# A change to a kernel

A Trainium2 kernel in Tile. Each change is traced through the code before it is run; then its result is given, and at the end why.

## The inputs

From the reference program:

~~~python
D_MODEL = 1024
BATCH = 1
SEQ = 256
DEPTH = 2
CHUNK = 64
Q_BLOCK = 128
N_GROUPS = 4
GROUP_WIDTH = D_MODEL // N_GROUPS
D_MIX = N_GROUPS * GROUP_WIDTH
HEAD_DIM = 64
N_HEADS_G = GROUP_WIDTH // HEAD_DIM
DIFF_D = HEAD_DIM // 2
Q_LORA = 256
KV_LORA = 128
QK_NOPE = 64
QK_ROPE = 32
V_HEAD = HEAD_DIM
ROPE_THETA = 10000.0
IDX_HEADS = 8
IDX_DIM = 32
TOPK_MAX = 256
BAND_CHUNKS = 8
REL_CLIP = 128
D_FF = 2816
N_EXPERTS = 8
TOP_K = 2
D_FF_EXPERT = 3584
N_DENSE = (DEPTH + 1) // 2
N_MOE = DEPTH // 2
EPS = 1e-6
IN_LAYOUT = (
    ('a_q', N_HEADS_G * 2 * DIFF_D), ('a_k', N_HEADS_G * 2 * DIFF_D), ('a_v', N_HEADS_G * 2 * DIFF_D),
    ('b_qd', Q_LORA), ('b_kvd', KV_LORA), ('b_kr', QK_ROPE),
    ('c_q', GROUP_WIDTH), ('c_k', GROUP_WIDTH), ('c_v', GROUP_WIDTH),
    ('c_qi', IDX_HEADS * IDX_DIM), ('c_ki', IDX_DIM), ('c_wi', IDX_HEADS),
    ('d_q', GROUP_WIDTH), ('d_k', GROUP_WIDTH), ('d_v', GROUP_WIDTH),
)
_drawn_inputs = setup_inputs
def setup_inputs(seed: int = 0) -> dict:
    key = jax.random.key(seed)
    ks = jax.random.split(key, 24)
    h = N_HEADS_G
    def nrm(k, shape, fan_in, s=1.0):
        return jax.random.normal(k, shape, jnp.float32) * (s * fan_in ** -0.5)
    def gain(k, shape):
        return 1.0 + 0.1 * jax.random.normal(k, shape, jnp.float32)
    return {
        'x': jax.random.normal(ks[0], (BATCH, SEQ, D_MODEL), jnp.float32),
        'c': jax.random.normal(ks[1], (BATCH, D_MODEL), jnp.float32),
        'ada_w': nrm(ks[2], (DEPTH, D_MODEL, 6 * D_MODEL), D_MODEL, 0.5),
        'ada_b': 0.02 * jax.random.normal(ks[3], (DEPTH, 6 * D_MODEL), jnp.float32),
        'mix_norm_g': gain(ks[4], (DEPTH, D_MODEL)),
        'ffn_norm_g': gain(ks[5], (DEPTH, D_MODEL)),
        'w_in': nrm(ks[6], (DEPTH, D_MODEL, D_IN), D_MODEL),
        'w_out': nrm(ks[7], (DEPTH, D_MIX, D_MODEL), D_MIX),
        'diff_lambda': 0.1 * jax.random.normal(ks[8], (DEPTH, 4, DIFF_D), jnp.float32),
        'diff_norm_g': gain(ks[9], (DEPTH, 2 * DIFF_D)),
        'mla_q_norm_g': gain(ks[10], (DEPTH, Q_LORA)),
        'mla_kv_norm_g': gain(ks[11], (DEPTH, KV_LORA)),
        'mla_w_uq': nrm(ks[12], (DEPTH, Q_LORA, h * (QK_NOPE + QK_ROPE)), Q_LORA),
        'mla_w_ukv': nrm(ks[13], (DEPTH, KV_LORA, h * (QK_NOPE + V_HEAD)), KV_LORA),
        'band_rel_bias': 0.2 * jax.random.normal(ks[14], (DEPTH, h, 2 * REL_CLIP + 1), jnp.float32),
        'ffn_w1': nrm(ks[15], (N_DENSE, D_MODEL, D_FF), D_MODEL),
        'ffn_w3': nrm(ks[16], (N_DENSE, D_MODEL, D_FF), D_MODEL),
        'ffn_w2': nrm(ks[17], (N_DENSE, D_FF, D_MODEL), D_FF),
        'moe_router': nrm(ks[18], (N_MOE, D_MODEL, N_EXPERTS), D_MODEL),
        'moe_w1': nrm(ks[19], (N_MOE, N_EXPERTS, D_MODEL, D_FF_EXPERT), D_MODEL),
        'moe_w3': nrm(ks[20], (N_MOE, N_EXPERTS, D_MODEL, D_FF_EXPERT), D_MODEL),
        'moe_w2': nrm(ks[21], (N_MOE, N_EXPERTS, D_FF_EXPERT, D_MODEL), D_FF_EXPERT),
        'final_norm_g': gain(ks[22], (D_MODEL,)),
    }
def setup_inputs(seed=0):
    import zlib
    import numpy as np
    out = dict(_drawn_inputs(seed))
    spreads = {}
    factors = {'diff_lambda': 3.77, 'mla_q_norm_g': 8.0, 'mla_kv_norm_g': 3.902, 'band_rel_bias': 3.832}
    for name, (base, spread) in spreads.items():
        noise = np.random.default_rng([zlib.crc32(name.encode()), seed]).standard_normal(out[name].shape)
        drawn = base * np.exp(spread * noise) if base else spread * noise
        out[name] = __import__('jax').numpy.asarray(drawn.astype(out[name].dtype))
    for name, factor in factors.items():
        out[name] = (out[name] * factor).astype(out[name].dtype)
    return out
~~~

## The kernel

This version passes the check below. Parts that the changes do not touch are left out, as marked.

~~~python
import math
from contextlib import ExitStack
import numpy as np
import concourse.bass as bass
import concourse.tile as tile
from concourse import mybir
from concourse._compat import with_exitstack
F32 = mybir.dt.float32
F32R = mybir.dt.float32r
BF = mybir.dt.bfloat16
I32 = mybir.dt.int32
U32 = mybir.dt.uint32
AF = mybir.ActivationFunctionType
ALU = mybir.AluOpType
AX = mybir.AxisListType
PSUM = bass.MemoryType.PSUM
P = 128
T = 256
D = 1024
KC = 8
# ... lines 21 to 23 left out
NE = 8
# ... lines 25 to 27 left out
S_C, S_MG, S_FG, S_AB, S_QG, S_KG, S_DG, N_S = 0, 8, 24, 40, 136, 140, 142, 144
C_TRI, C_IOTA, C_ALIBI, C_MASK, C_ROPE, N_C = 0, 128, 256, 1280, 1536, 1792
@with_exitstack
def trunk(ctx, tc, I, out):
    nc = tc.nc
    pe, act, dve, pool = nc.tensor, nc.scalar, nc.vector, nc.gpsimd
    const = ctx.enter_context(tc.tile_pool(name="const", bufs=1))
    ring = ctx.enter_context(tc.tile_pool(name="ring", bufs=NRAW))
    half = ctx.enter_context(tc.tile_pool(name="half", bufs=NHALF))
    main = ctx.enter_context(tc.tile_pool(name="main", bufs=1))
    ps = ctx.enter_context(tc.tile_pool(name="ps", bufs=1, space=PSUM))
    def bank(tag):
        return ps.tile([P, 512], F32, name=tag, tag=tag, bufs={"pj": 4, "sc": 2, "tp": 2}[tag])
    act.preload_act_table_set("natural_log_exp_and_others")
    def load(src, a, b):
        raw = ring.tile([P, 2048], F32, name="raw")
        v = raw[:, :a * b].rearrange("p (a b) -> p a b", a=a)
        nc.sync.dma_start(v, src)
        return v
    class Split:
        def __init__(self, v, a, b):
            self.per = max(1, 1024 // b)
            self.parts = []
            for k in range(0, a, self.per):
                n = min(self.per, a - k)
                hi = half.tile([P, 1024], F32R, name="hi")[:, :n * b].rearrange("p (a b) -> p a b", a=n)
                lo = half.tile([P, 1024], F32R, name="lo")[:, :n * b].rearrange("p (a b) -> p a b", a=n)
                act.copy(hi, v[:, k:k + n])
                dve.tensor_sub(lo, v[:, k:k + n], hi.bitcast(F32))
                self.parts.append((hi, lo))
        def __call__(self, k, c0, c1):
            hi, lo = self.parts[k // self.per]
            return hi[:, k % self.per, c0:c1], lo[:, k % self.per, c0:c1]
    def load_split(src, a, b):
        return Split(load(src, a, b), a, b)
    def rows(w, r0, nk, c0, c1):
        return w[r0:r0 + nk * P, c0:c1].rearrange("(k p) n -> p k n", p=P)
    class Acc:
        def __init__(self, tag):
            self.t = bank(tag)
            self.first = True
        def mm(self, o, lhsT, rhs, stop=False):
            pe.matmul(o, lhsT, rhs, start=self.first, stop=stop, skip_group_check=True)
            self.first = False
        def mm3(self, o, s, m, stop=False):
            self.mm(o, s[0], m[0])
            self.mm(o, s[0], m[1])
            self.mm(o, s[1], m[0], stop)
    def put_split(hi, lo, src):
        act.copy(hi, src)
        dve.tensor_sub(lo, src, hi.bitcast(F32))
    sm = const.tile([P, N_S], F32)
    nc.sync.dma_start(sm, I["small"])
    ident = const.tile([P, P], F32)
    nc.sync.dma_start(ident, I["ident"])
    x_raw = load(I["x"].rearrange("b (t p) d -> p (b t) d", p=P), 2, D)
    cz = const.tile([P, KC, 64], F32)
    dve.memset(cz, 0.0)
    sg = const.tile([P, KC], F32)
    act.activation(sg, sm[:, S_C:S_C + 8], AF.Exp, scale=-1.0)
    dve.tensor_scalar_add(sg, sg, 1.0)
    dve.reciprocal(sg, sg)
    dve.tensor_mul(cz[:, :, 32], sm[:, S_C:S_C + 8], sg)
    epst = const.tile([P, 1], F32)
# ... lines 92 to 97 stand in the diff
    class Ada:
        def __init__(self, l, m0, m1):
            self.l, self.m0, self.m1 = l, m0, m1
            self.todo = [(m, kh) for m in range(m0, m1) for kh in range(2)]
            self.acc = None
        def step(self):
            l, m0, m1 = self.l, self.m0, self.m1
            first = self.acc is None
            if first:
                self.acc = bank("pj")
            m, kh = self.todo.pop(0)
            w = load(rows(I["ada_w"][l], kh * 512, 4, m * 512, m * 512 + 512), 4, 512)
            for r in range(4):
                pe.matmul(self.acc[32 * r:32 * r + 32, :], cz[:, kh * 4 + r, 32 - (m - m0):64 - (m - m0)],
                          w[:, r, :], start=first, stop=not self.todo, skip_group_check=True,
                          tile_position=(0, 32 * r))
# ... lines 114 to 116 left out
            e = main.tile([P, 512], F32, name="rs")
# ... lines 118 to 133 left out
    def mod(l, i):
        return mods[l].rearrange("p m j -> p (m j)")[:, 8 * i:8 * i + 8]
    xT = const.tile([P, KC, T], F32)
    for t in range(2):
        for g in range(2):
            b = bank("tp").rearrange("p (k f) -> p k f", k=4)
            for k in range(4):
                pe.transpose(b[:, k], x_raw[:, t, (4 * g + k) * P:(4 * g + k + 1) * P], ident)
            dve.tensor_copy(xT[:, 4 * g:4 * g + 4, t * P:(t + 1) * P], b)
    def rsqrt_bcast(o, ms, n, f=1.0):
        u = main.tile([P, 2 * T], F32, name="rs")
        y, w = u[:, :n], u[:, T:T + n]
# ... lines 146 to 171 stand in the diff
            t = main.tile([P, T], F32, name="hn_t", bufs=2) if dst is None else dst[:, k]
            dve.tensor_mul(t, xT[:, k], rstd)
            yield t
    def modulate(l, gcol, ish, isc, ts, keep=None):
        A = main.tile([P, 8], F32, name="modA", bufs=2)
        dve.scalar_tensor_tensor(A, mod(l, isc), 1.0, sm[:, gcol:gcol + 8], op0=ALU.add, op1=ALU.mult)
        B = mod(l, ish)
        hi = main.tile([P, KC, T], F32R, name="hnh") if keep is None else None
# ... lines 180 to 193 stand in the diff
    xn = list(scaled(st.rstd(), xn))
    first = Ada(0, 0, 4)
    while first.todo:
        first.step()
    C = {}
    def constants_in():
        cst = load(I["cst"].rearrange("p (a n) -> p a n", a=1), 1, N_C)[:, 0]
        alibi = const.tile([P, 4, T], BF)
        dve.tensor_copy(alibi.rearrange("p h s -> p (h s)"), cst[:, C_ALIBI:C_ALIBI + 1024])
        mask = const.tile([P, T], F32)
        dve.tensor_copy(mask, cst[:, C_MASK:C_MASK + T])
        rope = const.tile([P, T], F32)
# ... lines 206 to 208 left out
        iota = const.tile([P, P], F32)
# ... lines 210 to 213 left out
    def mixer(l, wk, ts):
# ... lines 215 to 240 left out
        oTh = main.tile([P, KC, T], F32R, name="oTh")
        oTl = main.tile([P, KC, T], F32R, name="oTl")
        def attend(g, qk, ncomp, bias, v, rowed=False, extra=None, coef=None, post=None):
            for qt in range(2):
                n = P * (qt + 1)
                off = P if qt == 0 else 0
                sums = wk.tile([P, 8], F32, name="sums", bufs=2)
                probs = [None] * ncomp
# ... lines 249 to 252 left out
                for banks in turns:
                    accs = []
                    for js in banks:
                        acc = Acc("sc")
# ... lines 257 to 260 left out
                    for i in range(len(banks[0])):
                        for (acc, s), js in zip(accs, banks):
                            qk(acc, s[:, i], qt, js[i], n)
                    for (acc, s), js in zip(accs, banks):
# ... lines 265 to 267 left out
                        for i, j in enumerate(js):
                            dve.tensor_tensor_reduce(pr[:, i], s[:, i], bias(qt, j, off, n), scale=-1.0, scalar=-LOWEST,
                                                     op0=ALU.add, op1=ALU.min, accum_out=nm[:, i:i + 1])
                        for i, j in enumerate(js):
                            act.activation(pr[:, i], pr[:, i], AF.Exp, scale=-1.0, bias=nm[:, i:i + 1],
                                           accum_out=sums[:, j:j + 1])
                            probs[j] = pr[:, i]
# ... lines 275 to 289 stand in the diff
                    for h in range(4):
                        pe.transpose(b[:, h], probs[h][:, sb * P:sb * P + P], ident)
# ... lines 292 to 317 stand in the diff
                acc.mm(o, q[r:r + 64, h // 2, qt * P:qt * P + P], k[r:r + 64, h // 2, :n], True)
            return f
        def pair(c0, names, scale=1.0):
            aq, ak = Acc("pj"), Acc("pj")
            project(c0, c0 + 512, 4, [(aq, half2(aq)[:, 0], "fm", 0), (aq, half2(aq)[:, 1], "fm", 128),
                                      (ak, half2(ak)[:, 0], "fm", 256), (ak, half2(ak)[:, 1], "fm", 384)])
            k = wk.tile([P, 2, T], F32, name=names[1])
# ... lines 325 to 328 left out
            act.activation(q, half2(aq), AF.Copy, scale=scale)
# ... lines 330 to 338 left out
        def masked(qt, j, off, n):
# ... lines 340 to 358 left out
        dg = wk.tile([P, 1], F32, name="dg")
        dve.tensor_scalar_mul(dg, sm[:, S_DG + l:S_DG + l + 1], 1.0 - lam_init)
        sk = Acc("pj")
        raw = ring.tile([P, 2048], F32, name="raw")[:, :KC * 72].rearrange("p (k n) -> p k n", k=KC)
        nc.sync.dma_start(raw[:, :, :40], rows(w_in, 0, KC, 2208, 2248))
        nc.sync.dma_start(raw[:, :, 40:], rows(w_in, 0, KC, 1152, 1184))
        for k0 in range(0, KC, 4):
            w2_ = []
            for n in ("hi", "lo"):
                w2_.append(half.tile([P, 1024], F32R, name=n)[:, :512].rearrange("p (k n) -> p k n", k=4))
# ... lines 369 to 387 left out
        def indexer():
            for qt in range(2):
# ... lines 390 to 403 left out
                for i in range(8):
                    m8 = wk.tile([P, 8], F32, name="m8", bufs=2)
# ... lines 406 to 410 left out
        def group_c():
            cq, ck = pair(1184, ("cq", "ck"), 0.125)
            def slopes(acc, s, qt, js, off, n):
                acc.mm(s, ident_b, alibi[:, js.start:4:js.step, off:off + n])
            return lambda: attend(2, qk64(cq, ck), 4, lambda qt, j, off, n: sel[qt], cv, rowed=True, extra=slopes)
        def group_d():
            dq, dk = pair(2248, ("dq", "dk"), 0.125)
            adv = Acc("pj")
            project(2760, 3016, 8, [(adv, half2(adv)[:, 0], "tm0", 0), (adv, half2(adv)[:, 1], "tm1", 0)])
            vd = v_out("vd", adv)
            return lambda: attend(3, qk64(dq, dk), 4, lambda qt, j, off, n: rel[:, j, off:off + n], vd, rowed=True)
        def group_b():
            va, aqd = mixed(512, "va")
            qd = wk.tile([P, 2, T], F32, name="qd")
            act.copy(qd, half2(aqd))
            ab = Acc("pj")
            project(1024, 1152, 8, [(ab, half2(ab)[:, 0], "fm", 0)])
            kvd = wk.tile([P, 1, T], F32, name="kvd")
            act.copy(kvd, half2(ab)[:, 0:1])
            qnh = wk.tile([P, 2, T], F32R, name="qnh")
            qnl = wk.tile([P, 2, T], F32R, name="qnl")
            kvh = wk.tile([P, 1, T], F32R, name="kvh")
            kvl = wk.tile([P, 1, T], F32R, name="kvl")
# ... lines 434 to 440 stand in the diff
                for k in range(nk):
# ... lines 442 to 447 stand in the diff
            for k in range(2):
                w4 = wq_raw[:, k].rearrange("p (h n) -> p h n", h=4)
                for (o0, o1), (s0, s1) in (((0, 96), (0, 96)), ((96, 112), (80, 96)), ((112, 128), (64, 80))):
                    put_split(uqh[:, k, :, o0:o1], uql[:, k, :, o0:o1], w4[:, :, s0:s1])
            ukv = load_split(I["mla_w_ukv"][l].rearrange("(k p) n -> p k n", p=P), 1, 512)
            qb = wk.tile([96, 4, T], F32, name="qb")
            kb = wk.tile([96, 4, T], F32, name="kb")
            def turn(dst, src, nh):
                t1, t2 = (wk.tile([P, 512], F32, name="rl", bufs=2).rearrange("p (h n) -> p h n", h=2) for _ in range(2))
                dve.tensor_mul(t1[64:96, :nh], src[64:96], rope[64:96, None, :].to_broadcast([32, nh, T]))
                dve.tensor_mul(t2[64:96, :nh], src[96:128], rope[96:128, None, :].to_broadcast([32, nh, T]))
                dve.tensor_add(dst, t1[64:96, :nh], t2[64:96, :nh])
# ... lines 460 to 462 left out
            for h0 in range(0, 4, 2):
                a = Acc("pj")
                for h in range(2):
                    for k in range(2):
                        a.mm3(half2(a)[:, h], (uqh[:, k, h0 + h], uql[:, k, h0 + h]), (qnh[:, k], qnl[:, k]), k == 1)
                act.copy(qb[:64, h0:h0 + 2], half2(a)[:64])
                turn(qb[64:96, h0:h0 + 2], half2(a), 2)
            for h0 in range(0, 4, 2):
                a = Acc("pj")
                for h in range(2):
                    a.mm3(half2(a)[:, h], ukv(0, (h0 + h) * P, (h0 + h) * P + P), (kvh[:, 0], kvl[:, 0]), True)
                act.copy(kb[:64, h0:h0 + 2], half2(a)[:64])
            a = Acc("pj")
            uv = tuple(u.rearrange("p (h n) -> p h n", h=4)[:, :, 64:] for u in ukv(0, 0, 512))
            for t in range(2):
                a.mm3(half2(a)[:, t].rearrange("p (h n) -> p h n", h=4),
                      (kvh[:, 0, t * P:t * P + P], kvl[:, 0, t * P:t * P + P]), uv, True)
# ... lines 480 to 512 stand in the diff
        return scaled(st.rstd())
    def mix_out(l, oTh, oTl, tags):
        accs = [Acc(t) for t in tags]
        ys = [accs[k // 2].t[:, (k % 2) * T:(k % 2) * T + T] for k in range(KC)]
        order = [1, 0, 3, 2]
        for i, g in enumerate(order):
            w = load_split(rows(I["w_out"][l], g * 256, 2, 0, D), 2, D)
            for k in range(2):
                for d in range(KC):
                    accs[d // 2].mm3(ys[d], w(k, d * P, d * P + P), (oTh[:, 2 * g + k], oTl[:, 2 * g + k]),
                                     i == 3 and k == 1)
        return add_gated(ys, mod(l, 2))
    def dense(l, wk, ts):
# ... lines 526 to 529 left out
        w1, w3, w2 = I["ffn_w1"][0], I["ffn_w3"][0], I["ffn_w2"][0]
        gs = {}
        def hidden(s):
# ... lines 533 to 536 left out
            for f in range(2):
                acc = Acc("pj")
# ... lines 539 to 542 left out
                s1, gg = u[:, :T], u[:, T:]
# ... lines 544 to 550 left out
        def down(s):
            c = load_split(rows(w2, s * 256, 2, 0, D), 2, D)
            for f in range(2):
                for d in range(KC):
                    accs[d // 2].mm3(ys[d], c(f, d * P, d * P + P), gs[s][f], s == nst - 1 and f == 1)
# ... lines 556 to 562 left out
    with tc.tile_pool(name="wk", bufs=1) as wk:
# ... lines 564 to 567 left out
        ts = mix_out(0, *o, ["pj"] * 4)
        fill(2)
        ts = dense(0, wk, ts)
        fill(2)
        o = mixer(1, wk, ts)
        fill(16)
        ts = mix_out(1, *o, ["pj"] * 4)
    moe(tc, I, out, dict(locals()))
# ... lines 576 to 583 stand in the diff
        nc.sync.dma_start(rt, I["router"])
        acc = mk.tile([P, 2, D], F32, name="acc")
        for t in range(2):
            for g in range(2):
                b = bank("tp").rearrange("p (k f) -> p k f", k=4)
                for k in range(4):
                    pe.transpose(b[:, k], xT[:, 4 * g + k, t * P:(t + 1) * P], ident)
                act.copy(acc[:, t, g * 512:g * 512 + 512], b.rearrange("p k f -> p (k f)"))
        gfr = mk.tile([P, D], F32, name="gfr")
        for g in range(2):
            b = bank("tp").rearrange("p (k f) -> p k f", k=4)
            for k in range(4):
                pe.transpose(b[:, k], mod(1, 5)[:, 4 * g + k:4 * g + k + 1].to_broadcast([P, P]), ident)
            act.copy(gfr[:, g * 512:g * 512 + 512], b.rearrange("p k f -> p (k f)"))
        hn = mk.tile([P, KC, T], F32, name="xh")
        modulate(1, S_FG + 8, 3, 4, ts, keep=hn)
        lg = bank("tp")[:, :T]
        for kh in range(2):
            for r in range(4):
                pe.matmul(lg[32 * r:32 * r + 32], rt[:, kh * 4 + r], hn[:, kh * 4 + r], start=(kh == 0), stop=(kh == 1),
                          skip_group_check=True, tile_position=(0, 32 * r))
# ... lines 605 to 612 left out
        hth = main.tile([P, 2, D], F32R, name="hnh")
        htl = main.tile([P, 2, D], F32R, name="hnl")
        for t in range(2):
            for g in range(2):
                b = bank("pj").rearrange("p (k f) -> p k f", k=4)
                for k in range(4):
                    pe.transpose(b[:, k], hn[:, 4 * g + k, t * P:(t + 1) * P], ident)
                put_split(hth[:, t, g * 512:g * 512 + 512], htl[:, t, g * 512:g * 512 + 512],
                          b.rearrange("p k f -> p (k f)"))
        m8 = mk.tile([P, 2, 8], F32, name="m8")
        ix = mk.tile([P, 2, 8], U32, name="ix")
        ixf = mk.tile([P, 2, 8], F32, name="ixf")
        for t in range(2):
            dve.max(m8[:, t], lo_[:, t])
            dve.max_index(ix[:, t], m8[:, t], lo_[:, t])
        dve.tensor_copy(ixf, ix)
        oh = mk.tile([P, 2, 2, NE], F32, name="oh")
# ... lines 630 to 646 stand in the diff
        pp = Acc("tp")
        pv = pp.t[:, :24].rearrange("p (t e) -> p t e", t=3)
        pp.mm(pv[:, 0], tri_b, Sb[:, 0], True)
        pp.mm(pv[:, 1], ones_b, Sb[:, 0])
        pp.mm(pv[:, 1], tri_b, Sb[:, 1], True)
        pp.mm(pv[:, 2], ones_b, Sb[:, 0])
        pp.mm(pv[:, 2], ones_b, Sb[:, 1], True)
        pos = mk.tile([P, 3, NE], F32, name="pos")
        dve.tensor_copy(pos, pv)
        most = mk.tile([P, 1], F32, name="most")
        dve.tensor_reduce(most, pos[:, 2], AX.X, ALU.max)
        most_i = mk.tile([P, 1], I32, name="most_i")
        dve.tensor_copy(most_i, most)
        XG = {}
        def gather(pr):
            hot = mk.tile([P, 2, 2, P], F32R, name="hot", bufs=2)
            for e in range(2):
                for t in range(2):
                    dve.tensor_scalar(hot[:, t, e], iota, pos[:, t, 2 * pr + e:2 * pr + e + 1],
                                      S[:, t, 2 * pr + e:2 * pr + e + 1], op0=ALU.is_equal, op1=ALU.mult)
            where, names = (main, ("oTh", "oTl")) if pr % 2 == 0 else (mk, ("xh", "xl"))
            xh, xl = (where.tile([P, KC, T], F32R, name=n).rearrange("p k (e s) -> p k e s", e=2) for n in names)
            for k in range(KC):
                a = Acc("tp")
                v = a.t.rearrange("p (i e s) -> p i e s", i=2, e=2)
                for i, src in enumerate((hth, htl)):
                    for t in range(2):
# ... lines 674 to 680 stand in the diff
                    pe.transpose(b[:, t * P:t * P + P], hot[:, t, e].bitcast(F32), ident)
                dve.tensor_copy(st[:, e], b)
# ... lines 683 to 701 stand in the diff
                with tc.issue_after(last.ins):
                    act.preload_act_table_set("natural_log_exp_and_others")
            g = mk.tile([P, 512], F32, name="mg", bufs=2)
            dve.tensor_mul(g, h3, s1)
            return g
        def turn(g):
            b = bank("tp").rearrange("p (j s) -> p j s", j=4)
            for j in range(4):
                pe.transpose(b[:, j], g[:, j * P:j * P + P], ident)
            gh = mk.tile([P, 4, P], F32R, name="mgh", bufs=2)
            gl = mk.tile([P, 4, P], F32R, name="mgl", bufs=2)
            put_split(gh, gl, b)
            return gh, gl
        def down(e, c, gh, gl):
            if c == 0:
# ... lines 717 to 723 stand in the diff
                        oe[n].mm3(oe[n].t, (gh[:, jj], gl[:, jj]), ww(j, n * 512, n * 512 + 512),
# ... lines 725 to 756 stand in the diff
                at = mk.tile([P, 1], F32, name="bat", bufs=2)
                dve.tensor_scalar_add(at, pos[:, t, e:e + 1], -float(P))
                dve.tensor_scalar(hot[:, t], iota, at, S[:, t, e:e + 1], op0=ALU.is_equal, op1=ALU.mult)
            st = mk.tile([P, 2, T], F32, name="st", bufs=2)[:, 0]
            b = bank("tp")[:, :T]
# ... lines 762 to 768 stand in the diff
                    for t in range(2):
                        a.mm(a.t[:, :P], src[:, t, k * P:k * P + P], hot[:, t], i == 1 and t == 1)
                dve.tensor_copy(x[:, k], a.t[:, :P])
            oe = [Acc("sc"), Acc("sc")]
            for c in range(NC):
                hs = []
# ... lines 775 to 781 stand in the diff
                s1 = mk.tile([P, 512], F32, name="ms1", bufs=2)
                act.activation(s1, hs[0], AF.Silu)
                g = mk.tile([P, 512], F32, name="mg", bufs=2)
                dve.tensor_mul(g, hs[1], s1)
                b = bank("tp").rearrange("p (j s) -> p j s", j=4)
                for j in range(4):
                    pe.transpose(b[:, j], g[:, j * P:j * P + P], ident)
# ... lines 789 to 811 stand in the diff
        for t in range(2):
            fo = ring.tile([P, 2048], F32, name="raw")
            sq, o = fo[:, :D], fo[:, D:]
            ss = mk.tile([P, 1], F32, name="fss", bufs=2)
            act.activation(sq, acc[:, t], AF.Square, accum_out=ss)
            v = mk.tile([P, 1], F32, name="fv", bufs=2)
            dve.tensor_scalar(v, ss, 1.0 / D, EPS, op0=ALU.mult, op1=ALU.add)
            y = mk.tile([P, 1], F32, name="fy", bufs=2)
            act.activation(y, v, AF.Ln)
            act.activation(y, y, AF.Exp, scale=-0.5)
            z = mk.tile([P, 1], F32, name="fz", bufs=2)
            dve.tensor_mul(z, v, y)
# ... lines 824 to 831 stand in the diff
    return (np.arange(P)[:, None] < 64) & (np.arange(T)[None, :] >= 192)
def constants():
    cst = np.zeros((P, N_C), np.float32)
    i = np.arange(P)
    cst[:, C_TRI:C_TRI + P] = i[:, None] < i[None, :]
    cst[:, C_IOTA:C_IOTA + P] = i[None, :]
# ... lines 838 to 857 left out
    offset = np.clip(np.arange(P)[:, None] + P - np.arange(T)[None, :], -128, 128) + 128
# ... lines 859 to 879 left out
~~~

## The check

Each version is built for the chip and then run in the instruction-level simulator with its race detector on. The run must end, and the outputs must be finite and agree with the reference within bounds. A version can fail by a data race, a semaphore race, a deadlock, NaN or inf, wrong values, a read of memory that it has not written, or a refusal by the build. The simulator fills memory that was never written with NaN and refuses most reads of bytes that still belong to an earlier tile. Tile gives a tile its slot at its first write; tiles of one tag take their slots in the order in which the code first writes them, while other ready work may be reordered; a deadlock over slots is found when the kernel is built. The race detector takes semaphore waits and drains, with what follows from them, as order. Queue order serves between TensorE's matmuls and transposes, except in the row-tile case below; on another engine it does not order a compute instruction's write after an earlier compute instruction's read, whatever the distance. It also counts as data races, when nothing orders them, two engines on one PSUM bank and 32-partition quadrant, reads included; two matmuls from different row tiles of one tiling mode into one bank and quadrant; and two Pool instructions in which different Q7 cores both read or both write the same 16 partitions, the cores being counted from each operand's start partition. A wait on an engine's compute instruction covers its earlier compute instructions. Most reads of SBUF or PSUM bytes last written under another tensor's name are refused, padding included.

## Change 1, to the kernel above

~~~diff
--- before.py
+++ after.py
@@ -92,6 +92,10 @@
     dve.memset(epst, EPS)
     ones_d = const.tile([P, P], F32)
     dve.memset(ones_d, 1.0 / D)
+    blocks = const.tile([P, P], F32)
+    dve.memset(blocks, 0.0)
+    for i in range(0, P, 64):
+        dve.memset(blocks[i:i + 64, i:i + 64], 1.0 / 64)
     ident_b = const.tile([P, P], BF)
     dve.tensor_copy(ident_b, ident)
     mods = {l: const.tile([P, 12, 4], F32, name=f"mods{l}") for l in range(2)}
@@ -146,26 +150,19 @@
         act.activation(w, ms, AF.Ln, bias=epst, scale=f)
         act.activation(y, w, AF.Exp, scale=-0.5)
         dve.scalar_tensor_tensor(w, ms, EPS / f, y, op0=ALU.add, op1=ALU.mult)
-        dve.tensor_mul(w, w, y)
-        dve.tensor_scalar(w, w, -0.5 * f, 1.5, op0=ALU.mult, op1=ALU.add)
-        dve.tensor_mul(o, w, y)
+        dve.scalar_tensor_tensor(w, w, -0.5 * f, y, op0=ALU.mult, op1=ALU.mult)
+        dve.scalar_tensor_tensor(o, w, 1.5, y, op0=ALU.add, op1=ALU.mult)
     class Stats:
-        def __init__(self):
-            self.sum = main.tile([P, T], F32, name="sqs")
-            self.n = 0
+        def __init__(self, nk):
+            self.nk, self.n, self.ms = nk, 0, bank("tp")[:, :T]
         def add(self, x):
-            if self.n == 0:
-                act.activation(self.sum, x, AF.Square)
-            else:
-                sq = main.tile([P, T], F32, name="sq", bufs=2)
-                act.activation(sq, x, AF.Square)
-                dve.tensor_add(self.sum, self.sum, sq)
+            sq = main.tile([P, T], F32, name="sq", bufs=2)
+            act.activation(sq, x, AF.Square)
+            pe.matmul(self.ms, ones_d, sq, start=(self.n == 0), stop=(self.n == self.nk - 1))
             self.n += 1
         def rstd(self):
-            ms = bank("tp")[:, :T]
-            pe.matmul(ms, ones_d, self.sum, start=True, stop=True)
             o = main.tile([P, T], F32, name="rstd")
-            rsqrt_bcast(o, ms, T, 8.0 / self.n)
+            rsqrt_bcast(o, self.ms, T, 8.0 / self.nk)
             return o
     def scaled(rstd, dst=None):
         for k in range(KC):
@@ -180,14 +177,14 @@
         lo = main.tile([P, KC, T], F32R, name="hnl") if keep is None else None
         for k, t in enumerate(ts):
             if keep is not None:
-                dve.tensor_scalar(keep[:, k], t, A[:, k:k + 1], B[:, k:k + 1], op0=ALU.mult, op1=ALU.add)
+                act.activation(keep[:, k], t, AF.Identity, scale=A[:, k:k + 1], bias=B[:, k:k + 1])
                 continue
             u = main.tile([P, T], F32, name="hn_u", bufs=2)
             act.activation(hi[:, k], t, AF.Identity, scale=A[:, k:k + 1], bias=B[:, k:k + 1])
-            dve.tensor_scalar(u, t, A[:, k:k + 1], B[:, k:k + 1], op0=ALU.mult, op1=ALU.add)
+            act.activation(u, t, AF.Identity, scale=A[:, k:k + 1], bias=B[:, k:k + 1])
             dve.tensor_sub(lo[:, k], u, hi[:, k].bitcast(F32))
         return hi, lo
-    st = Stats()
+    st = Stats(KC)
     for k in range(KC):
         st.add(xT[:, k])
     xn = main.tile([P, KC, T], F32, name="oTh")
@@ -275,15 +272,15 @@
                 rs = wk.tile([P, 8], F32, name="rsum", bufs=2)
                 dve.reciprocal(rs[:, :ncomp], sums[:, :ncomp])
                 if coef is not None:
-                    cf = wk.tile([P, 4], F32, name="cf", bufs=2)
-                    dve.scalar_tensor_tensor(cf, sums[:, 0:8:2], coef, rs[:, 1:8:2], op0=ALU.mult, op1=ALU.mult)
+                    dve.tensor_scalar_mul(rs[:, 1:8:2], rs[:, 1:8:2], coef)
                     for h in range(4):
-                        dve.scalar_tensor_tensor(probs[2 * h], probs[2 * h + 1], cf[:, h:h + 1], probs[2 * h],
-                                                 op0=ALU.mult, op1=ALU.add)
+                        dve.tensor_scalar_mul(probs[2 * h], probs[2 * h], rs[:, 2 * h:2 * h + 1])
+                        dve.scalar_tensor_tensor(probs[2 * h], probs[2 * h + 1], rs[:, 2 * h + 1:2 * h + 2],
+                                                 probs[2 * h], op0=ALU.mult, op1=ALU.add)
                     probs = probs[0::2]
-                    r4 = rs[:, 0:8:2]
                 else:
-                    r4 = rs[:, :4]
+                    for h in range(4):
+                        dve.tensor_scalar_mul(probs[h], probs[h], rs[:, h:h + 1])
                 pts = []
                 for sb in range(qt + 1):
                     b = bank("tp").rearrange("p (h n) -> p h n", h=4)
@@ -292,26 +289,17 @@
                     pt = wk.tile([P, 4, P], F32, name="pt", bufs=2)
                     act.copy(pt, b)
                     pts.append(pt)
-                ob = bank("tp")[:, :256].rearrange("p (h d) -> p h d", h=4)
-                for h in range(4):
+                ob = bank("tp")[:, :256].rearrange("p (c n) -> p c n", c=2)
+                for c in range(2):
                     for sb in range(qt + 1):
-                        pe.matmul(ob[:, h], pts[sb][:, h], v[:, sb, h * 64:h * 64 + 64], start=(sb == 0),
-                                  stop=(sb == qt))
-                o = wk.tile([P, 4, 64], F32, name="o", bufs=2)
-                dve.tensor_mul(o, ob, r4[:, :, None].to_broadcast([P, 4, 64]))
+                        for i in range(2):
+                            h = 2 * c + i
+                            pe.matmul(ob[64 * i:64 * i + 64, c], v[:, sb, h * 64:h * 64 + 64], pts[sb][:, h],
+                                      start=(sb == 0), stop=(sb == qt), skip_group_check=True,
+                                      tile_position=(0, 64 * i))
                 if post is not None:
-                    o = post(o)
-                b = bank("tp")[:, :256].rearrange("p (c n) -> p c n", c=2)
-                of = o.rearrange("p h d -> p (h d)")
-                for c in range(2):
-                    pe.transpose(b[:, c], of[:, c * P:c * P + P], ident)
-                dh, dl = (x[:, 2 * g:2 * g + 2, qt * P:qt * P + P] for x in (oTh, oTl))
-                if g == 0:
-                    u = wk.tile([P, 2, P], F32, name="ou")
-                    dve.tensor_scalar_mul(u, b, dg)
-                    put_split(dh, dl, u)
-                else:
-                    put_split(dh, dl, b)
+                    ob = post(ob)
+                put_split(*(x[:, 2 * g:2 * g + 2, qt * P:qt * P + P] for x in (oTh, oTl)), ob)
         def qk64(q, k):
             def f(acc, o, qt, h, n):
                 r = 64 * (h % 2)
@@ -434,7 +422,7 @@
             qg = wk.tile([P, 2], F32, name="qg")
             dve.tensor_scalar_mul(qg, sm[:, S_QG + 2 * l:S_QG + 2 * l + 2], 96.0 ** -0.5)
             for src, nk, gain, dh, dl in ((qd, 2, qg, qnh, qnl), (kvd, 1, sm[:, S_KG + l:S_KG + l + 1], kvh, kvl)):
-                st = Stats()
+                st = Stats(nk)
                 for k in range(nk):
                     st.add(src[:, k])
                 rstd = st.rstd()
@@ -442,6 +430,8 @@
                     u = main.tile([P, T], F32, name="hn_u", bufs=2)
                     dve.scalar_tensor_tensor(u, src[:, k], gain[:, k:k + 1], rstd, op0=ALU.mult, op1=ALU.mult)
                     put_split(dh[:, k], dl[:, k], u)
+            return va, lambda: group_b2(qnh, qnl, kvh, kvl)
+        def group_b2(qnh, qnl, kvh, kvl):
             wq_raw = load(I["mla_w_uq"][l].rearrange("(k p) n -> p k n", p=P), 2, 384)
             uqh = half.tile([P, 1024], F32R, name="hi").rearrange("p (k h n) -> p k h n", k=2, h=4)
             uql = half.tile([P, 1024], F32R, name="lo").rearrange("p (k h n) -> p k h n", k=2, h=4)
@@ -480,33 +470,37 @@
             vb = v_out("vb", a)
             def qk_b(acc, o, qt, h, n):
                 acc.mm(o, qb[:, h, qt * P:qt * P + P], kb[:, h, :n], True)
-            return va, lambda: attend(1, qk_b, 4, masked, vb)
+            return lambda: attend(1, qk_b, 4, masked, vb)
         def group_a(va):
             aq, aks = pair(0, (None, "aks"))
             spread(aq, 32.0 ** -0.5)
             def qk_a(acc, o, qt, j, n):
                 acc.mm(o, mq[:, j, qt * P:qt * P + P], aks[:, j // 4, :n], True)
-            def post_a(o):
-                sq = wk.tile([P, 4, 64], F32, name="o2")
-                act.activation(sq, o, AF.Square)
-                ms = wk.tile([P, 4], F32, name="ms4")
-                dve.tensor_reduce(ms, sq, AX.X, ALU.add)
-                r = wk.tile([P, 4], F32, name="rs4")
-                rsqrt_bcast(r, ms, 4, 1.0 / 64)
-                o2 = wk.tile([P, 4, 64], F32, name="o3")
-                dve.tensor_mul(o2, o, r[:, :, None].to_broadcast([P, 4, 64]))
-                return o2
+            def post_a(ob):
+                sq = wk.tile([P, 256], F32, name="o2")
+                act.activation(sq, ob.rearrange("p c n -> p (c n)"), AF.Square)
+                ms = bank("tp")[:, :256]
+                pe.matmul(ms, blocks, sq, start=True, stop=True)
+                r = wk.tile([P, 256], F32, name="o3")
+                rsqrt_bcast(r, ms, 256)
+                u = wk.tile([P, 2, P], F32, name="ou")
+                dve.scalar_tensor_tensor(u, ob, dg, r.rearrange("p (c n) -> p c n", c=2), op0=ALU.mult, op1=ALU.mult)
+                return u
             return lambda: attend(0, qk_a, 8, lambda qt, j, off, n: alibi[:, j // 2, off:off + n], va, coef=nlam,
                                   post=post_a)
         indexer()
-        va, attend_b = group_b()
+        va, up_b = group_b()
+        attend_a = group_a(va)
+        attend_b = up_b()
+        attend_a()
         attend_b()
-        group_a(va)()
-        group_d()()
-        group_c()()
+        attend_d = group_d()
+        attend_d()
+        attend_c = group_c()
+        attend_c()
         return oTh, oTl
     def add_gated(ys, gate):
-        st = Stats()
+        st = Stats(KC)
         for k in range(KC):
             dve.scalar_tensor_tensor(xT[:, k], ys[k], gate[:, k:k + 1], xT[:, k], op0=ALU.mult, op1=ALU.add)
             st.add(xT[:, k])
@@ -576,8 +570,8 @@
 def moe(tc, I, out, L):
     nc = tc.nc
     pe, act, dve = nc.tensor, nc.scalar, nc.vector
-    ring, main, bank, Acc, load, load_split, rows, put_split, modulate, mod, ts, xT, ident, epst, sm = (
-        L[n] for n in "ring main bank Acc load load_split rows put_split modulate mod ts xT ident epst sm".split())
+    ring, main, bank, Acc, load, Split, rows, put_split, modulate, mod, ts, xT, ident, epst, sm = (
+        L[n] for n in "ring main bank Acc load Split rows put_split modulate mod ts xT ident epst sm".split())
     iota, tri_b, ones_b = (L["C"][n] for n in ("iota", "tri_b", "ones_b"))
     with tc.tile_pool(name="mk", bufs=1) as mk:
         rt = mk.tile([P, KC, 32], F32, name="rt")
@@ -630,17 +624,7 @@
         for t in range(2):
             for i in range(2):
                 dve.tensor_scalar(oh[:, t, i], iota[:, :NE], ixf[:, t, i:i + 1], None, op0=ALU.is_equal)
-        gt = mk.tile([P, 2, 2], F32, name="gt")
-        dve.tensor_sub(gt[:, :, 1], m8[:, :, 1], m8[:, :, 0])
-        act.activation(gt[:, :, 1], gt[:, :, 1], AF.Exp)
-        dve.tensor_scalar_add(gt[:, :, 0], gt[:, :, 1], 1.0)
-        dve.reciprocal(gt[:, :, 0], gt[:, :, 0])
-        dve.tensor_mul(gt[:, :, 1], gt[:, :, 1], gt[:, :, 0])
-        G = mk.tile([P, 2, NE], F32, name="G")
         S = mk.tile([P, 2, NE], F32, name="S")
-        for t in range(2):
-            dve.tensor_scalar(G[:, t], oh[:, t, 0], gt[:, t, 0:1], None, op0=ALU.mult)
-            dve.scalar_tensor_tensor(G[:, t], oh[:, t, 1], gt[:, t, 1:2], G[:, t], op0=ALU.mult, op1=ALU.add)
         dve.tensor_add(S, oh[:, :, 0], oh[:, :, 1])
         Sb = mk.tile([P, 2, NE], BF, name="Sb")
         dve.tensor_copy(Sb, S)
@@ -674,7 +658,7 @@
                         a.mm(v[:, i], src[:, t, k * P:k * P + P], hot[:, t], t == 1)
                 act.copy(xh[:, k], v[:, 0])
                 dve.tensor_copy(xl[:, k], v[:, 1])
-            st = mk.tile([P, 2, T], F32R, name="st", bufs=2)
+            st = mk.tile([P, 2, T], F32, name="st", bufs=2)
             for e in range(2):
                 b = bank("tp")[:, :T]
                 for t in range(2):
@@ -683,19 +667,34 @@
             XG[pr] = xh, xl, st
         NC = D_FFE // 512
         GS, OE = {}, {}
-        def up(w, e, c):
+        queue, loaded = [], []
+        def wants(kind, e, c):
+            w = I["moe_" + kind][0, e]
+            for i in range(2):
+                if kind == "w2":
+                    queue.append((rows(w, c * 512 + i * 256, 2, 0, D), 2, D))
+                else:
+                    queue.append((rows(w, i * 512, 4, c * 512, c * 512 + 512), 4, 512))
+        def ahead(n):
+            while len(loaded) < n and queue:
+                src, a, b = queue.pop(0)
+                loaded.append((load(src, a, b), a, b))
+        def take():
+            ahead(1)
+            return Split(*loaded.pop(0))
+        def up(e, c):
             xh, xl, _ = XG[e // 2]
             a = Acc("pj")
             for kh in range(2):
-                ww = load_split(rows(w, kh * 512, 4, c * 512, c * 512 + 512), 4, 512)
+                ww = take()
                 for k in range(4):
                     kk = kh * 4 + k
                     a.mm3(a.t, (xh[:, kk, e % 2], xl[:, kk, e % 2]), ww(k, 0, 512), kk == KC - 1)
             return a.t
         def up1(e, c):
-            return up(I["moe_w1"][0, e], e, c)
+            return up(e, c)
         def up3(e, c, h1):
-            h3 = up(I["moe_w3"][0, e], e, c)
+            h3 = up(e, c)
             s1 = mk.tile([P, 512], F32, name="ms1", bufs=2)
             last = act.activation(s1, h1, AF.Silu)
             if (e, c) == steps[-1]:
@@ -717,7 +716,7 @@
                 OE[e] = [Acc("sc"), Acc("sc")]
             oe = OE[e]
             for jh in range(2):
-                ww = load_split(rows(I["moe_w2"][0, e], c * 512 + jh * 256, 2, 0, D), 2, D)
+                ww = take()
                 for j in range(2):
                     jj = jh * 2 + j
                     for n in range(2):
@@ -725,32 +724,21 @@
                                   c == NC - 1 and jj == 3)
         def back(e):
             st = XG[e // 2][2]
+            os = []
             for n in range(2):
-                o = mk.tile([P, 512], F32, name="eo")
+                o = mk.tile([P, 512], F32, name="eo", bufs=2)
                 dve.tensor_mul(o, OE[e][n].t, gfr[:, n * 512:n * 512 + 512])
-                oh_ = mk.tile([P, 512], F32R, name="eoh", bufs=2)
-                ol_ = mk.tile([P, 512], F32R, name="eol", bufs=2)
-                put_split(oh_, ol_, o)
-                for t in range(2):
-                    a = Acc("tp")
-                    a.mm(a.t, st[:, e % 2, t * P:t * P + P], oh_)
-                    a.mm(a.t, st[:, e % 2, t * P:t * P + P], ol_, True)
+                os.append(o)
+            for t in range(2):
+                for n in range(2):
+                    b = bank("tp")
+                    pe.matmul(b, st[:, e % 2, t * P:t * P + P], os[n], start=True, stop=True)
                     d = acc[:, t, n * 512:n * 512 + 512]
-                    dve.scalar_tensor_tensor(d, a.t, G[:, t, e:e + 1], d, op0=ALU.mult, op1=ALU.add)
-        steps = [(e, c) for e in range(NE) for c in range(NC)]
-        gather(0)
-        g = up3(0, 0, up1(0, 0))
-        for i, (e, c) in enumerate(steps):
-            if e % 2 == 1 and c == 3 and e + 1 < NE:
-                gather(e // 2 + 1)
-            if i + 1 < len(steps):
-                h1 = up1(*steps[i + 1])
-            gT = turn(g)
-            if i + 1 < len(steps):
-                g = up3(*steps[i + 1], h1)
-            down(e, c, *gT)
-            if c == NC - 1:
-                back(e)
+                    dve.scalar_tensor_tensor(d, b, G[:, t, e:e + 1], d, op0=ALU.mult, op1=ALU.add)
+        def spare_load(src, a, b):
+            v = mk.tile([P, KC, T], F32, name="xh").rearrange("p k t -> p (k t)").rearrange("p (a b) -> p a b", a=a)
+            nc.sync.dma_start(v, src)
+            return v
         def beyond(e):
             hot = mk.tile([P, 2, 2, P], F32R, name="hot", bufs=2)[:, :, 0]
             for t in range(2):
@@ -762,7 +750,7 @@
             for t in range(2):
                 pe.transpose(b[:, t * P:t * P + P], hot[:, t].bitcast(F32), ident)
             dve.tensor_copy(st, b)
-            x = main.tile([P, KC, T], F32, name="oTh")[:, :, :P]
+            x = mk.tile([P, KC, T], F32, name="xl")[:, :, :P]
             for k in range(KC):
                 a = Acc("tp")
                 for i, src in enumerate((hth, htl)):
@@ -775,7 +763,7 @@
                 for w in (I["moe_w1"][0, e], I["moe_w3"][0, e]):
                     a = Acc("pj")
                     for kh in range(2):
-                        ww = load(rows(w, kh * 512, 4, c * 512, c * 512 + 512), 4, 512)
+                        ww = spare_load(rows(w, kh * 512, 4, c * 512, c * 512 + 512), 4, 512)
                         for k in range(4):
                             a.mm(a.t, x[:, kh * 4 + k], ww[:, k], kh == 1 and k == 3)
                     hs.append(a.t)
@@ -789,23 +777,56 @@
                 gT = mk.tile([P, 4, P], F32, name="mgh", bufs=2)
                 act.copy(gT, b)
                 for jh in range(2):
-                    ww = load(rows(I["moe_w2"][0, e], c * 512 + jh * 256, 2, 0, D), 2, D)
+                    ww = spare_load(rows(I["moe_w2"][0, e], c * 512 + jh * 256, 2, 0, D), 2, D)
                     for j in range(2):
                         for n in range(2):
                             oe[n].mm(oe[n].t, gT[:, jh * 2 + j], ww[:, j, n * 512:n * 512 + 512],
                                      c == NC - 1 and jh == 1 and j == 1)
             for n in range(2):
-                o = mk.tile([P, 512], F32, name="eo")
+                o = mk.tile([P, 512], F32, name="eo", bufs=2)
                 dve.tensor_mul(o, oe[n].t, gfr[:, n * 512:n * 512 + 512])
                 for t in range(2):
                     a = Acc("tp")
                     a.mm(a.t, st[:, t * P:t * P + P], o, True)
                     d = acc[:, t, n * 512:n * 512 + 512]
                     dve.scalar_tensor_tensor(d, a.t, G[:, t, e:e + 1], d, op0=ALU.mult, op1=ALU.add)
-        many = nc.values_load(most_i[0:1, 0:1], min_val=0, max_val=T)
-        with tc.If(many > P):
-            for e in range(NE):
-                beyond(e)
+        steps = [(e, c) for e in range(NE) for c in range(NC)]
+        wants("w1", 0, 0)
+        wants("w3", 0, 0)
+        for i, (e, c) in enumerate(steps):
+            if i + 1 < len(steps):
+                wants("w1", *steps[i + 1])
+                wants("w3", *steps[i + 1])
+            wants("w2", e, c)
+        gather(0)
+        gt = mk.tile([P, 2, 2], F32, name="gt")
+        dve.tensor_sub(gt[:, :, 1], m8[:, :, 1], m8[:, :, 0])
+        act.activation(gt[:, :, 1], gt[:, :, 1], AF.Exp)
+        dve.tensor_scalar_add(gt[:, :, 0], gt[:, :, 1], 1.0)
+        dve.reciprocal(gt[:, :, 0], gt[:, :, 0])
+        dve.tensor_mul(gt[:, :, 1], gt[:, :, 1], gt[:, :, 0])
+        G = mk.tile([P, 2, NE], F32, name="G")
+        for t in range(2):
+            dve.tensor_scalar(G[:, t], oh[:, t, 0], gt[:, t, 0:1], None, op0=ALU.mult)
+            dve.scalar_tensor_tensor(G[:, t], oh[:, t, 1], gt[:, t, 1:2], G[:, t], op0=ALU.mult, op1=ALU.add)
+        g = up3(0, 0, up1(0, 0))
+        for i, (e, c) in enumerate(steps):
+            if e % 2 == 1 and c == 3 and e + 1 < NE:
+                gather(e // 2 + 1)
+            if i + 1 < len(steps):
+                h1 = up1(*steps[i + 1])
+            gT = turn(g)
+            if i + 1 < len(steps):
+                g = up3(*steps[i + 1], h1)
+            down(e, c, *gT)
+            if c == NC - 1:
+                back(e)
+            if (e, c) == (3, NC - 1):
+                ahead(5)
+                many = nc.values_load(most_i[0:1, 0:1], min_val=0, max_val=T)
+                with tc.If(many > P):
+                    for x in range(NE):
+                        beyond(x)
         fg = ring.tile([P, 2048], F32, name="raw")[:, :D]
         fgi = I["final_norm_g"]
         nc.sync.dma_start(fg, bass.AP(tensor=fgi.tensor, offset=fgi.offset, ap=[[0, P], [1, D]]))
@@ -824,8 +845,10 @@
             dve.tensor_mul(z, z, y)
             dve.tensor_scalar(z, z, -0.5, 1.5, op0=ALU.mult, op1=ALU.add)
             dve.tensor_mul(z, z, y)
-            dve.scalar_tensor_tensor(o, acc[:, t], z, fg, op0=ALU.mult, op1=ALU.mult)
-            nc.sync.dma_start(out[0, t * P:t * P + P], o)
+            for n in range(0, D, 512):
+                dve.scalar_tensor_tensor(o[:, n:n + 512], acc[:, t, n:n + 512], z, fg[:, n:n + 512], op0=ALU.mult,
+                                         op1=ALU.mult)
+                nc.sync.dma_start(out[0, t * P:t * P + P, n:n + 512], o[:, n:n + 512])
 NRAW = 5
 NHALF = 4
 def hidden():
~~~

### Trace

1. Hunks in order.
- `blocks`: new const tile, 512 B per partition, three DVE memsets.
- `rsqrt_bcast`: three DVE ops become two. `Stats` holds one "tp" bank (bufs=2) and accumulates `nk` matmuls.
- `modulate`: the scale-and-shift moves to ScalarE `Identity`.
- `attend`: probabilities are normalised before the transpose; `ob` comes out feature-major by column tiles; the final transposes go.
- `group_b` is split; `post_a` is rewritten with a third "tp" bank; the call order changes.
- `moe`: `gt`, `G` move behind `gather(0)`; `st` becomes F32; weights come through `queue`/`loaded`; `back` uses one fp32 matmul; `spare_load` uses tag "xh", `x` tag "xl"; the `If` moves to step (3, last) behind `ahead(5)`; the output store is halved.

2. `rsqrt_bcast`. w = (ms+EPS/f)·y, then w·(−0.5f)·y, then o = (w+1.5)·y. That is the old Newton step. `ones_d` is 1/1024 and f = 8/nk: nk=2 gives f·ms = sum/256, nk=1 gives sum/128. `Stats` runs `start` at n=0, `stop` at nk−1. In `add_gated` the `ys` sit in "pj" banks for `mix_out`, so the "tp" slot is free; the tags of `dense` are left out. Between a `Stats` constructor and its `rstd` no printed line takes another "tp" bank.

3. `attend` arithmetic. New: p0·rs0 + p1·(rs1·coef). Old: (p0 + p1·sum0·coef·rs1)·rs0, the same value. The matmul has lhsT `v[:, sb, h*64:h*64+64]` (128 keys × 64) and rhs `pts[sb][:, h]` (128 keys × 128 queries), so partition 64i+d of chunk c holds feature (2c+i)·64+d, the layout the old transposes gave.

4. Do the groups in `ob` clear each other's bits? qt=1, c=0: sb0 i0 start (quadrants 0–1), sb0 i1 start (quadrants 2–3), sb1 i0 and i1 accumulate. The Trainium skill, "PSUM — Partial Sum Buffer", says a first matmul clears bits only in the quadrants it writes and leaves data. c=1 starts after c=0 has finished, clearing bits only. Both are column tiles of row tile 0, so queue order suffices.

5. "tp" slots in group a, qt=1: b(sb0), b(sb1), `ob`, `ms`. `ob` needs b(sb0)'s slot, freed by `act.copy(pt, b)`. `ms` needs b(sb1)'s slot, freed likewise, while `ob` stays live until `u`. Two live of two; no cycle. `blocks` gives the mean over each 64-partition head, so f=1. In `u` [P,512] n=256 fits both halves. `dg` was a per-partition scalar on the transposed layout and is so again. The DVE op for `u` has one PSUM tensor, `ob`; the rsqrt op has one, `ms`.

6. Call order. `group_b2` now writes `qb`, `kb`, `vb` before `attend_a`. `qnh`… are `wk` tiles of their own names. `v_out` takes distinct names "va", "vb". Group a's `aq`, `aks` are evacuated by `spread` and `pair`, partly left out; the printed lines show no shared tag.

7. Queue order. Queue: w1(0), w3(0), then per step w1(i+1), w3(i+1), w2(i), two entries each. Consumption: `up1(0,0)`, `up3(0,0)`, then per step `up1`, `up3`, `down`, two `take` each. They match, including the last step, which has only w2. NC = 3584/512 = 7; step (3,6) is i=27.

8. `ahead(5)`. At i=27 `loaded` is empty, since `take` pops what it loads. Five loads follow: w1(4,1)×2, w3(4,1)×2, w2(4,0) first half. NRAW = 5, so all "raw" slots are held across the `If`; earlier raw tiles are released by splits issued before it. Does the `If` body need a raw slot? `beyond` now calls `spare_load` in both places and no printed line calls `load` or `Split`. That closes the ring.

9. What else is live across the `If`? At i=27 `g = up3(*steps[28], h1)` has been written: one "mg" slot of two, read by `turn(g)` after the `If`. `beyond` takes one "mg" tile per c and releases it after four transposes; the other slot serves these in turn. "pj": h1, h3 are consumed before. "sc": `OE[3]` is released by `back(3)`; `OE[4]` opens at i=28. "st": `XG[2]` holds one slot, `XG[1]`'s is released by `back(3)`; `beyond` uses one per expert. "hot", "ms1", "mgh", "eo" have no tile alive.

10. Tags "xh", "xl" (bufs=1 in `mk`). `gather(pr)` uses them for odd pr: `XG[1]`, experts 2 and 3. Its last reader is `up3(3,6)`, issued at i=26. `gather(2)` ran at (3,3) into `main` "oTh"/"oTl", which is live, and `beyond` no longer touches that tag. `gather(3)` comes at (5,3), after the `If`. So both slots are free at i=27. Inside: w1 kh0 load, four matmuls, release, kh1 load, and so on; each tile's readers precede the next load. The view [P,2048] splits as 4×512 or 2×1024, fully written by the DMA. `x[:, k]` is written for columns :128 and read there only.

11. Moved names. `G` is written before the loop; its first reader is `back(0)` at i=6. `m8`, `oh` are single tiles still holding their values. The `Exp` for `gt` precedes the first `Silu`; `beyond` uses `Silu` in the midst of the Silu phase, and the preload at `steps[-1]` still precedes the final `Ln`. `steps` is defined before `up3` is called. `beyond` adds into `acc` earlier, and addition order changes only rounding. The loop variable `x` does not shadow `e`.

12. `back`. `st` F32 is written by `dve.tensor_copy(st[:, e], b)`; lhsT and rhs are both fp32, 128×128 against 128×512, one bank. `os` holds two "eo" tiles with bufs=2, and both "eo" call sites say bufs=2. Space in `mk` shrinks: "eoh", "eol" (8 KiB) go, "eo" gains 2 KiB.

13. `modulate`. `Identity` with pointer scale and bias already writes `hi`; `u` and `keep` are fp32 SBUF outputs, and the Trainium skill, "ScalarE: Activation LUTs", lists identity in every table set with a 1 ULP budget. `u` and `hi` come from the same evaluation, so `lo` is the rounding remainder. The output halves 0:512 and 512:1024 cover D.

14. Weighing. No traced line gives wrong values, an unwritten read or a bank conflict. The riskiest new part is the `If` in mid-loop with all five "raw" slots, one "mg" and one "st" slot held; it is closed by `ww = spare_load(...)` and `x = mk.tile([P, KC, T], F32, name="xl")`, whose slots were last read at i=26. The Trainium skill does not say how slots pass across a conditional block; a slot deadlock there, or a refusal of the 64-column fp32 tile, is the residual risk. The forecast is a pass.

Verdict before the run: it passes the check (chance of passing: 70 in 100).

### Result

The version deadlocked.

~~~text
DeadlockException: Deadlock detected!
Tile hi_14334 (needed by I-14336, InstTensorCopy from kernel.py::55) is waiting for a slot of tag 'hi' (without tag= or offset=, a tile's tag is its name) of pool 'half' (bufs=4); all of that tag's slots are held by hi_14284, hi_14288, hi_14304, hi_14308.
Tile st_10914 (needed by I-10906, BassTileConditionalBlock from kernel.py::827) is waiting for a slot of tag 'st' (without tag= or offset=, a tile's tag is its name) of pool 'mk' (bufs=2); only 1 of that tag's slots is held (by st_10269), but this control-flow block can't start until as many are free as its body uses.
Tile raw_14445 (needed by I-14446, InstDMACopy from kernel.py::45) is waiting for a slot of tag 'raw' (without tag= or offset=, a tile's tag is its name) of pool 'ring' (bufs=5); all of that tag's slots are held by raw_10886, raw_10888, raw_10890, raw_14400, raw_14423.
If the tiles on a line above must be live at the same time, raise bufs= for their tag or give some of them another tag.
  line 899, in kernel: with tile.TileContext(nc, schedule_with_timeline_sim=True) as tc:
~~~

## Trying a fix

The second line names the fault: the conditional block needs tag "st", one of whose 2 slots st_10269 holds, and cannot start until as many slots are free as its body uses. `beyond` writes eight "st" tiles in turn, so it counts both. At step (3, NC - 1) `XG[2]` already owns one, last read by `back(5)` after the block. The "hi" and "raw" lines are weights queued behind that stall. The change set it off by moving the `If` from after the loop. Step 9 counted one "st" per expert as enough. The same slip holds for "mg": `g` of `steps[28]` is live until `turn(g)`, while `beyond` uses both slots. A repair must give the body slots that no outside tile holds; separate single-slot tags keep the new position and the outer double buffers.

~~~diff
--- before.py
+++ after.py
@@ -746,5 +746,5 @@
                 dve.tensor_scalar_add(at, pos[:, t, e:e + 1], -float(P))
                 dve.tensor_scalar(hot[:, t], iota, at, S[:, t, e:e + 1], op0=ALU.is_equal, op1=ALU.mult)
-            st = mk.tile([P, 2, T], F32, name="st", bufs=2)[:, 0]
+            st = mk.tile([P, T], F32, name="bst")
             b = bank("tp")[:, :T]
             for t in range(2):
@@ -770,5 +770,5 @@
                 s1 = mk.tile([P, 512], F32, name="ms1", bufs=2)
                 act.activation(s1, hs[0], AF.Silu)
-                g = mk.tile([P, 512], F32, name="mg", bufs=2)
+                g = mk.tile([P, 512], F32, name="bmg")
                 dve.tensor_mul(g, hs[1], s1)
                 b = bank("tp").rearrange("p (j s) -> p j s", j=4)
~~~

With "bst" and "bmg" the body shares no tag with a tile live across the `If`: "hot", "ms1", "mgh", "eo", "xh", "xl" and the PSUM tags have finished their earlier readers, and "raw" is not used inside. The two tags add 3 KiB per partition, below the 6 KiB net that "eoh", "eol" and the wider "eo" left in `mk`. What remains is a fault hidden by the build failure, such as a race in the column tiles or around the block. Chance of passing: 82 in 100.

The patched version passed the check.

The pass confirms that giving the body its own "bst" and "bmg" lets the block start, and the patch cures the fault; the patched version was not run on a chip. The pass does not prove the "mg" half, which no message reported and no run tested alone. Nothing printed shows whether `many > P` held in the run, so the pass by itself does not show that the body of the block computes right values. The forecast's "wider `eo`" is a second slot of the same width. The patch gives up double buffering of these two tiles between turns inside `beyond`.

## Why change 1 failed

The deciding rule comes from the message: the block "can't start until as many are free as its body uses". The cycle closes because `back(5)`, the last reader of the held "st" tile, takes "eo" and "tp" tiles that the code writes after those of the body.

Before the change the `If` stood after the loop, where `back(7)` had released the last "st" tile and `turn` the last "mg" tile.

On a chip. The build stops while the instructions are being ordered, so no program exists and nothing reaches a chip.

The trace in hindsight. Step 9 reached the place and closed it wrongly: "`XG[2]` holds one slot, `XG[1]`'s is released by `back(3)`; `beyond` uses one per expert." The count of held slots was right. The step assumed, unchecked, that the eight "st" tiles of the body could pass in turn through the one free slot, as in straight-line code. It said the same of "mg": "the other slot serves these in turn".

The printed code showed two tags with bufs=2, each held by a tile written before the `If` and read after it, and each allocated repeatedly inside it. `spare_load` and the move of `x` to "xl" had removed that overlap for "raw" and "oTh" only.

Step 14 said that `spare_load` and the "xl" tile close the risk of the held "mg" and "st" slots too, but those lines free neither tag. It named a slot deadlock there as residual risk yet forecast a pass. Steps 7, 8, 10 and 12 hold on a recount.

To carry over. When a `tc.If` moves into a pipelined loop, list each tag that its body allocates and check whether a tile of that tag is written before the block and read after it. The block starts only when as many slots are free as its body uses, so one free slot of two did not serve a body that allocates the tag repeatedly.
